# A change to a kernel

A Trainium2 kernel in raw Bass. Each change is traced through the code before it is run; then its result is given, and at the end why.

## The inputs

From the reference program:

~~~python
D_MODEL = 1024
BATCH = 1
SEQ = 256
DEPTH = 2
CHUNK = 64
Q_BLOCK = 128
NORM_EPS = 1e-6
NEG_INF = -1e30
N_EVEN = (DEPTH + 1) // 2
N_ODD = DEPTH // 2
RWKV_HEAD_DIM = 64
RWKV_WIDTH = D_MODEL // 2
RWKV_HEADS = RWKV_WIDTH // RWKV_HEAD_DIM
DECAY_LORA = 64
ICLR_LORA = 64
GATE_LORA = 160
RWKV_GN_EPS = 1e-5 * RWKV_HEAD_DIM
RWKV_SPLITS = (RWKV_WIDTH, 2 * RWKV_WIDTH, 3 * RWKV_WIDTH,
               3 * RWKV_WIDTH + DECAY_LORA, 3 * RWKV_WIDTH + DECAY_LORA + ICLR_LORA)
RWKV_COLS = 3 * RWKV_WIDTH + DECAY_LORA + ICLR_LORA + GATE_LORA
S5_WIDTH = D_MODEL - RWKV_WIDTH
S5_GROUP = 16
S5_GROUPS = S5_WIDTH // S5_GROUP
S5_STATE = 64
S5_DT_MIN = 1e-3
S5_DT_MAX = 1e-1
IN_COLS = RWKV_COLS + S5_WIDTH
MIX_WIDTH = RWKV_WIDTH + S5_WIDTH
DIFF_HEAD_DIM = 64
DIFF_V_DIM = 2 * DIFF_HEAD_DIM
DIFF_HEADS = D_MODEL // DIFF_V_DIM
DIFF_WIDTH = DIFF_HEADS * DIFF_V_DIM
MEM_LEN = 256
MEM_HEADS = 4
MEM_HEAD_DIM = D_MODEL // MEM_HEADS
D_FF = 2816
N_EXPERTS = 8
TOP_K = 2
def setup_inputs(seed=0):
    out = dict(first_inputs(seed))
    for name, value in second_inputs(seed + 1).items():
        if name != "x":
            out[name + "_2"] = value
    return out
def setup_inputs(seed=0):
    import zlib
    import numpy as np
    out = dict(_drawn_inputs(seed))
    spreads = {}
    factors = {'norm_xattn': 4.277,
     'norm_mem': 3.4,
     'xa_q_gain': 3.645,
     'xa_k_gain': 3.684,
     'rw_k_k': 7.463,
     's5_lam_re': 200.0,
     's5_b_glu': 2.719,
     'da_lam_q1': 25.817,
     'q_norm_2': 3.664,
     'conv_b_2': 5.832,
     'da_q_gain': 4.366,
     'da_k_gain': 4.727,
     'da_lam_k2': 4.632,
     'da_sub_gain': 4.121,
     'moe_b_router': 16.68}
    for name, (base, spread) in spreads.items():
        noise = np.random.default_rng([zlib.crc32(name.encode()), seed]).standard_normal(out[name].shape)
        drawn = base * np.exp(spread * noise) if base else spread * noise
        out[name] = jnp.asarray(drawn.astype(out[name].dtype))
    for name, factor in factors.items():
        out[name] = (out[name] * factor).astype(out[name].dtype)
    return out
~~~

## The kernel

This version passes the check below. Parts that the changes do not touch are left out, as marked.

~~~python
from contextlib import ExitStack
import numpy as np
import concourse.bass as bass
from concourse import mybir
F32 = mybir.dt.float32
F32R = mybir.dt.float32r
ALU = mybir.AluOpType
ACT = mybir.ActivationFunctionType
AX_X = mybir.AxisListType.X
P = 128
T = 256
TT = T // P
D = 1024
# ... lines 14 to 20 stand in the diff
N_EXPERTS = 8
D_FE = 3584
# ... lines 23 to 26 left out
CROWD = P
LN2 = float(np.log(2.0))
LN_EXP = "natural_log_exp_and_others"
def const_arrays():
# ... lines 31 to 46 left out
    c["slots"] = np.tile(np.arange(T, dtype=f), (P, 1))
    strict = (i[:, None] < i[None, :]).astype(f)
    upto = (i[:, None] <= i[None, :]).astype(f)
    rows = [strict, upto, strict, -upto]
# ... lines 51 to 55 left out
    half = 16
# ... lines 57 to 73 left out
class Signal:
    def __init__(self, sem):
        self.sem, self.base, self.total = sem, 0, 0
    def tick(self, n=1):
        self.total += n
        return n
    def at(self, n):
        return self.base + n
class Chunk:
    def __init__(self, slot, use, src, dst, pos):
        self.slot, self.use, self.src, self.dst, self.pos = slot, use, src, dst, pos
        self.release = None
def build(nc, ins, out, stop):
    with ExitStack() as ctx:
# ... lines 88 to 90 left out
        def sig(name):
            if name not in signals:
                signals[name] = Signal(ctx.enter_context(nc.semaphore(name)))
            return signals[name]
        h = sb("h", DT, T)
# ... lines 96 to 107 stand in the diff
        EPS_COL, ZERO_COL, GN_COL, RS_COL, NLAM, ONE_COL, HALFPI = range(7)
# ... lines 109 to 118 left out
        def take_parts(name, *shape):
            used[0] += -used[0] % 8
            start = used[0]
            take(*shape)
            return nc.alloc_sbuf_tensor_at(name, [P, *shape], F32R, offset=scratch_at + 4 * start)
# ... lines 124 to 127 left out
        landed = [sig(f"landed{i}") for i in range(RING)]
        phases = [0]
        block = ctx.enter_context(nc.Block())
        def end_phase():
            phases[0] += 1
            n = 4 * phases[0]
            for body in (block.tensor, block.vector, block.scalar, block.gpsimd):
                @body
                def _(eng):
                    eng.drain().then_inc(fence.sem, 1)
                    eng.wait_ge(fence.sem, n)
# ... lines 139 to 142 left out
        pos = [0]
# ... lines 144 to 156 left out
        def need(pe, c):
            pe.wait_ge(landed[c.slot].sem, 16 * (c.use + 1))
        def three(pe, dst, l, r, first, last_):
            pe.matmul(dst, l[0], r[0], start=first, stop=False, skip_group_check=True)
            pe.matmul(dst, l[0], r[1], start=False, stop=False, skip_group_check=True)
            return pe.matmul(dst, l[1], r[0], start=False, stop=last_, skip_group_check=True)
        def ordered(eng, s, ins_):
            ins_.then_inc(s.sem, s.tick())
            eng.wait_ge(s.sem, s.total)
        act_own, dve_own = sig("act_own"), sig("dve_own")
        COLS = {}
        loads = []
        at = [0]
# ... lines 170 to 199 left out
        at[0] = 2 * P
# ... lines 201 to 211 left out
        def colv(name, n=1, off=0):
            a = COLS[name] + off
            return col[:, a:a + n]
        W_AT = SCRATCH - 2 * SPLITS * CHUNK
        XP_AT = W_AT - 2 * DT * T
# ... lines 217 to 220 left out
        x_parts = parts_at(XP_AT, "x_parts", 2, DT, T)
        o_parts = parts_at(OP_AT, "o_parts", 2, DT, T)
        x_plain = scratch[:, XP_AT:XP_AT + DT * T].rearrange("p (a b) -> p a b", a=DT)
# ... lines 224 to 227 left out
        def rebase():
            for s in signals.values():
                s.base = s.total
        class Weights:
# ... lines 232 to 244 left out
            def upper(self, act, n):
# ... lines 246 to 248 left out
                act.wait_ge(landed[c.slot].sem, 16 * (c.use + 1))
# ... lines 250 to 253 left out
            def lower(self, dve, n):
# ... lines 255 to 258 left out
                dve.tensor_tensor(self.lo[:, n % SPLITS], ring[:, c.slot], self.hi[:, n % SPLITS].bitcast(F32),
                                  ALU.subtract).then_inc(self.rest.sem, self.rest.tick())
# ... lines 261 to 266 left out
        flow = {}
        x_hi, x_lo, x_squared, x_gathered = sig("x_hi"), sig("x_lo"), sig("x_squared"), sig("x_gathered")
# ... lines 269 to 275 left out
        def tile3(pe, c, a, x, ready=None):
# ... lines 277 to 287 left out
        def rows3(pe, c, t, x, ready=None):
# ... lines 289 to 300 left out
        def x_ready():
# ... lines 302 to 308 stand in the diff
                    pool.wait_ge(x_squared.sem, x_squared.at(n + 1))
                    if n > 1:
# ... lines 311 to 327 stand in the diff
                   .then_inc(x_lo.sem, x_lo.tick())
        def sum_x(pe, full=True, rows=False):
            pe.wait_ge(x_gathered.sem, flow["gathered"])
# ... lines 331 to 336 left out
        def root_x(act, full=True, rows=False, load=False):
# ... lines 338 to 348 left out
            act.wait_ge(act_own.sem, act_own.total)
# ... lines 350 to 356 stand in the diff
            def _(pe):
                for n in range(DT):
                    marks.append(tile3(pe, c0 + n // 2, n % 2 * P, o_parts, ready if n == 0 else None))
# ... lines 360 to 372 left out
            def _(act):
                for n in range(DT):
# ... lines 375 to 380 stand in the diff
        def pairs_and_carry(made, banks, gain, used_up):
# ... lines 382 to 404 left out
        def setup():
# ... lines 406 to 409 left out
            tables = take(5, P)
# ... lines 411 to 413 left out
            consts_in, rows_in, memory_in = sig("consts_in"), sig("rows_in"), sig("memory_in")
            vectors_in, late_in = sig("vectors_in"), sig("late_vectors_in")
            early, late = [c for c in pieces if c[0] < 2 * P], [c for c in pieces if c[0] >= 2 * P]
            turned, moved, cleared = sig("turned"), sig("moved"), sig("cleared")
            @block.gpsimd
            def _(pool):
                pool.memset(tables, 0.0).then_inc(cleared.sem, cleared.tick())
                pool.memset(ones[:], 1.0).then_inc(cleared.sem, cleared.tick())
                for c, v in ((EPS_COL, EPS), (ZERO_COL, 0.0), (GN_COL, 1e-5 * 64), (RS_COL, 9 * LN2), (ONE_COL, 1.0)):
                    pool.memset(misc[:, c:c + 1], v).then_inc(cleared.sem, cleared.tick())
            @block.sync
            def _(sp):
                sp.wait_ge(cleared.sem, cleared.at(1))
                for a, n, off, w, src in early:
                    sp.dma_start(tables[a % P:a % P + n, a // P, off:off + w], src)\
                      .then_inc(vectors_in.sem, vectors_in.tick(16))
            @block.scalar
            def _(act):
                act.dma_start(mrow, ins["mem"][0].rearrange("(t p) d -> p t d", p=P)).then_inc(memory_in.sem, memory_in.tick(16))
                act.dma_start(ident[:], ins["c_ident"]).then_inc(consts_in.sem, consts_in.tick(16))
                act.dma_start(xrow, ins["x"][0].rearrange("(t p) d -> p t d", p=P)).then_inc(rows_in.sem, rows_in.tick(16))
                act.dma_start(half_ones[:], ins["c_half_ones"]).then_inc(consts_in.sem, consts_in.tick(16))
# ... lines 436 to 458 left out
                for i, n in enumerate(("s5_c_re", "s5_c_im")):
                    rows = ins[n][0].rearrange("g i p -> (g i) p").rearrange("(m q) p -> q m p", q=P)
                    for a in range(2):
                        act.dma_start(cn[:, i, :, 64 * a:64 * a + 64], rows).then_inc(s5_in.sem, s5_in.tick(16))
            @block.tensor
            def _(pe):
                pe.wait_ge(consts_in.sem, consts_in.at(32))
                pe.wait_ge(rows_in.sem, rows_in.at(16))
                for i, src in enumerate((xrow, mrow)):
                    if i:
                        pe.wait_ge(moved.sem, moved.at(2))
                    for m in range(DT):
                        n = i * DT + m
                        if n >= 4:
                            pe.wait_ge(dve_own.sem, dve_own.at(n - 3))
# ... lines 474 to 497 left out
        def attend(items, last, on=None):
# ... lines 499 to 507 left out
            turned, moved, mixed, stored = sig("turned"), sig("moved"), sig("mixed"), sig("out_copied")
# ... lines 509 to 681 left out
            def gain(n):
                return colv("xa_q_gain" if n < 8 else "xa_k_gain", 1, 2 * l + n % 2)
            @block.gpsimd
            def _(pool):
                pool.memset(no_bias, 0.0).then_inc(cleared.sem, cleared.tick())
# ... lines 687 to 792 left out
        def up_and_down(xp, acts, c0, free, ready, after=None, wide=False):
# ... lines 794 to 937 left out
        def load_const(dst, name, where=None):
            s_ = sig("consts_in")
            @block.scalar
            def _(act):
                act.dma_start(dst, ins[name]).then_inc(s_.sem, s_.tick(16))
# ... lines 943 to 957 left out
            def _(pool):
                pool.memset(kz, 0.0).then_inc(cleared.sem, cleared.tick())
                pool.wait_ge(consts_in.sem, consts_in.at(16))
                for hd in range(DT):
                    pool.tensor_scalar(bias[:, hd], distance, -8.0 * 2.0 ** (-8.0 * (hd + 1) / DT), None, ALU.mult)\
                        .then_inc(cleared.sem, cleared.tick())
# ... lines 964 to 1092 left out
            def _(dve):
                weights.lower(dve, first_chunk)
                for n in range(DT):
                    carry_lo(dve, n, gain, False)
                for c in range(1, SPLITS):
                    weights.lower(dve, first_chunk + c)
            gather_squares()
        def gather_y(y, wait, lead=None, load=False):
# ... lines 1101 to 1113 left out
            def _(pool):
                for n in range(1, DT - 1):
                    pool.wait_ge(x_squared.sem, x_squared.at(n + 1))
                    if n > 1:
                        pool.wait_ge(x_gathered.sem, x_gathered.at(n - 1))
                    pool.tensor_tensor(x_sum, x_sum, x_sq[:, n % 2], ALU.add).then_inc(x_gathered.sem, x_gathered.tick())
# ... lines 1120 to 1127 left out
            def _(act):
                act.wait_ge(x_summed.sem, x_summed.at(1))
                ordered(act, act_own, act.activation(x_log, bank[7][:, 0:T], ACT.Ln, scale=1.0 / D,
                                                     bias=misc[:, EPS_COL:EPS_COL + 1]))
                act.activation(x_root, x_log, ACT.Exp, scale=-0.5).then_inc(x_rooted.sem, x_rooted.tick())
# ... lines 1133 to 1136 left out
            def _(pe):
                for n in range(DT):
                    marks.append(tile3(pe, c0 + n // 2, n % 2 * P, o_parts, ready if n == 0 else None))
            @block.vector
            def _(dve):
                for n in range(DT):
                    dve.wait_ge(tiles_done.sem, marks[n])
                    dve.tensor_copy(y[:, n], bank[(first + n) % 4][:, 0:T]).then_inc(evicted.sem, evicted.tick())
                    if n % 2 and n < DT - 1:
                        weights.lower(dve, c0 + n // 2 + SPLITS)
# ... lines 1147 to 1151 left out
            def _(dve):
                for b in range(4):
                    dve.wait_ge(tiles_done.sem, made[b])
                    dve.tensor_copy(y[:, 2 * b:2 * b + 2], bank[4 + b][:, :].rearrange("p (a b) -> p a b", a=2))\
                       .then_inc(h_new.sem, h_new.tick())
# ... lines 1157 to 1178 left out
            def _(dve):
                weights.lower(dve, left)
# ... lines 1181 to 1197 left out
            def _(act):
                for n in range(DT):
                    act.wait_ge(added.sem, added.at(n + 1))
                    act.activation(sq[:, n], h[:, n], ACT.Square).then_inc(squared.sem, squared.tick())
            @block.tensor
            def _(pe):
                for n in range(DT):
                    pe.wait_ge(squared.sem, squared.at(n + 1))
                    mm = pe.matmul(bank[6][:, 0:T], ones[:], sq[:, n], start=n == 0, stop=n == DT - 1)
                mm.then_inc(summed.sem, summed.tick())
# ... lines 1208 to 1269 left out
            def _(act):
                act.dma_start(row_f, ins["b_f_2"][l:l + 1].to_broadcast([P, 6])).then_inc(consts_in.sem, consts_in.tick(16))
# ... lines 1272 to 1299 left out
            def _(pool):
                pool.memset(spread, 0.0).then_inc(cleared.sem, cleared.tick())
# ... lines 1302 to 1658 left out
            def _(pool):
                for i in range(FT):
                    rest_of_act(pool, i, prod, acts)
# ... lines 1662 to 1954 left out
                def o(i_):
                    ordered(dve, dve_own, i_)
# ... lines 1957 to 2066 left out
        def rwkv(y, v0, mixed, late, plan_):
# ... lines 2068 to 2085 left out
            def _(pool):
                pool.memset(resets, 1.0).then_inc(reset_in.sem, reset_in.tick())
                pool.wait_ge(reset_in.sem, reset_in.at(1))
                pool.memset(resets.rearrange("p j (c t) -> p j c t", c=CH)[:, :, :, 0:1], 0.0)\
                    .then_inc(reset_in.sem, reset_in.tick())
# ... lines 2091 to 2198 left out
                def o(i_):
                    ordered(dve, dve_own, i_)
# ... lines 2201 to 2429 left out
            def _(act):
# ... lines 2431 to 2457 left out
                act.activation(ot[:, :, P:T], four(bank[1][:, :]), ACT.Copy).then_inc(o_ready.sem, o_ready.tick())
# ... lines 2459 to 2520 left out
            def _(dve):
# ... lines 2522 to 2543 left out
                            rest(j - 1)
# ... lines 2545 to 2552 stand in the diff
            xt_parts = [take_parts("xt_hi", TT, D),
                        nc.alloc_sbuf_tensor_at("xt_lo", [P, TT, D], F32R, offset=memn_at)]
            minus = take_parts("minus", P)
# ... lines 2556 to 2564 stand in the diff
            routing = used[0]
# ... lines 2566 to 2615 stand in the diff
            def _(dve):
                def o(i_):
                    ordered(dve, dve_own, i_)
                def wide(v_):
                    return v_[:, :, None].to_broadcast([P, TT, E])
                def first_of(hit, src, dst):
                    o(dve.tensor_tensor(eq, src, wide(hit), ALU.is_equal))
                    for t in range(TT):
# ... lines 2624 to 2636 stand in the diff
                    o(dve.scalar_tensor_tensor(out=lg[:, t], in0=bank[4 + t][:, 0:E], scalar=x_col[:, 2 * t:2 * t + 1],
# ... lines 2638 to 2644 left out
                dve.tensor_tensor(pick, one, two, ALU.add).then_inc(chosen.sem, chosen.tick())
# ... lines 2646 to 2649 left out
                o(dve.tensor_tensor(gates, one, wide(top[:, 5]), ALU.mult))
# ... lines 2651 to 2666 stand in the diff
            gt = take(TT, T)
# ... lines 2668 to 2674 left out
            ye_parts = take_parts("ye_parts", 2, D)
# ... lines 2676 to 2682 stand in the diff
            scaled_slot, to_token = take(TT, T), take(TT, T)
            release(rooms)
            weight_hi = take_parts("weight_hi", AHEAD, CHUNK)
            weight_lo = take_parts("weight_lo", AHEAD, CHUNK)
            pos[0] += -pos[0] % RING
            use0 = list(slot_use)
            srcs = []
# ... lines 2690 to 2693 left out
            for a in range(0, D_FE, 512):
                for w_ in (wg, wu):
                    for k in (0, 4):
                        srcs.append(lambda e, a=a, k=k, w_=w_: w_[:, e, k:k + 4, a:a + 512])
            for k in range(0, ET, 2):
# ... lines 2699 to 2707 stand in the diff
                sig(n) for n in ("moe_gathered", "moe_fetched", "moe_tokens_lo", "moe_gate_turned", "moe_gate_copied", "moe_done"))
# ... lines 2709 to 2711 left out
            g_ready, g_gathered, g_fetched, g_gate_in, g_gate_out, g_gated, g_multiplied, g_done, g_y_out, g_back, g_added = (
# ... lines 2713 to 2719 stand in the diff
                   g_multiplied: ET, g_done: 2 * ET + ET // 2, g_y_out: 1, g_back: 4, g_added: 4}
            def wait(eng, s_, e, n):
                eng.wait_ge(s_.sem, e * per[s_] + (s_.base + n))
# ... lines 2723 to 2730 stand in the diff
                for e in range(E):
                    body(e, e % 2, e == 0, e == E - 1)
            def make_slots(dve, pair):
# ... lines 2734 to 2752 stand in the diff
                wait(pe, g_ready, e, 1)
# ... lines 2754 to 2818 left out
            def expert_gates(dve, e):
                all_slots(dve, e)
                for i in range(ET):
# ... lines 2822 to 2825 left out
                    if i % 4 == 3:
                        dve.sem_inc(weights_lo.sem, 4)
                for i in range(ET // 2):
                    wait(dve, g_done, e, 2 * ET + i + 1)
                    dve.sem_inc(weights_lo.sem, 1)
# ... lines 2831 to 2836 left out
            def slot(m, odd):
                return (m + NC * odd) % AHEAD
# ... lines 2839 to 2849 stand in the diff
                        for t in range(TT):
# ... lines 2851 to 2857 stand in the diff
                        mm = pe.matmul(dst[:, q * T:(q + 1) * T], ye_parts[:, c_, (2 * b + q) * P:(2 * b + q + 1) * P],
                                       from_slot[:], start=c_ == 0, stop=c_ == 1)
                mm.then_inc(back.sem, 1)
            def leave(pe, e):
                for half in range(2):
                    wait(pe, y_out, e, half + 1)
# ... lines 2864 to 2873 stand in the diff
                        wait(pe, gate_out, e, 1)
# ... lines 2875 to 2879 left out
                def body(e, odd, first, last):
                    pair_wait(pe, tokens_lo, e // 2, 4)
                    pair_wait(pe, fetched, e // 2, 5)
                    for b in range(NB):
                        for which in range(2):
                            if b >= 2 and which == 0:
                                wait(pe, multiplied, e, b - 1)
                            for half in range(2):
                                m = 4 * b + 2 * which + half
                                wait(pe, weights_lo, e, m + 1)
# ... lines 2890 to 2896 stand in the diff
                                leave(pe, e - 1)
# ... lines 2898 to 2909 left out
                    for i in range(ET // 2):
                        m = UP + i
                        wait(pe, weights_lo, e, m + 1)
# ... lines 2913 to 2922 left out
                        if i == 4 and odd and not last:
# ... lines 2924 to 2931 stand in the diff
                wait(pe, y_rest, E - 1, 2)
# ... lines 2933 to 2959 stand in the diff
                        if m < UP and m % 4 == 1:
# ... lines 2961 to 2963 left out
                            if b == 0:
                                pair_wait(act, fetched, e // 2, 5)
                            act.activation(sg[:, b % 2], bank[2 * b % 4][:, :], ACT.Silu, scale=share[:, odd, 1:2])\
                               .then_inc(gated.sem, 1)
# ... lines 2968 to 2976 stand in the diff
                                   .then_inc(y_out.sem, 1)
# ... lines 2978 to 2982 left out
                        if m in turned_:
                            j = turned_[m]
                            wait(act, acts_turned, e, j + 1)
                            act.activation(acts_parts[:, 0, 4 * j:4 * j + 4],
# ... lines 2987 to 3012 stand in the diff
                    for m in range(NC):
                        if m < UP and m % 4 == 3:
# ... lines 3015 to 3044 left out
                for b in range(4):
# ... lines 3046 to 3059 stand in the diff
                with act.Else():
                    with act.Fori(0, E) as e:
# ... lines 3062 to 3072 stand in the diff
                s_.tick(E * n)
            for s_, n in of_pair.items():
                s_.tick(E // 2 * n)
            free_base = weights_lo.base
# ... lines 3077 to 3093 stand in the diff
        board_rows = nc.dram_tensor("bias_rows", (P, 6, 384), F32, kind="Internal").ap()
        setup()
        k0, v0, p_ = layer0_mixer()
        ready = cross_attention(0, {"q": p_["q0"]}, (k0, v0))
        out_and_carry(p_["o0"], ready, lambda n: colv("norm_ffn", 1, n))
        swiglu(p_, lambda n: colv("norm_mix", 1, DT + n))
# ... lines 3100 to 3107 stand in the diff
            ready = hybrid(l, p_, l > 0)
            y = scratch[:, 0:DT * T].rearrange("p (a b) -> p a b", a=DT)
# ... lines 3110 to 3118 left out
        def _(sp):
            last = [(None, None)] * RING
            for c in plan:
# ... lines 3122 to 3124 left out
                if last[c.slot][0] is not None:
                    sp.wait_ge(*last[c.slot])
                sp.dma_start(c.dst, c.src).then_inc(landed[c.slot].sem, 16)
# ... lines 3128 to 3150 left out
~~~

## The check

Each version is built for the chip and then run in the instruction-level simulator with its race detector on. The run must end, and the outputs must be finite and agree with the reference within bounds. A version can fail by a data race, a semaphore race, a deadlock, NaN or inf, wrong values, a read of memory that it has not written, or a refusal by the build. The simulator fills memory that was never written with NaN and refuses most reads of bytes that still belong to an earlier tile. The race detector takes semaphore waits and drains, with what follows from them, as order. Queue order serves between TensorE's matmuls and transposes, except in the row-tile case below; on another engine it does not order a compute instruction's write after an earlier compute instruction's read, whatever the distance. It also counts as data races, when nothing orders them, two engines on one PSUM bank and 32-partition quadrant, reads included; two matmuls from different row tiles of one tiling mode into one bank and quadrant; and two Pool instructions in which different Q7 cores both read or both write the same 16 partitions, the cores being counted from each operand's start partition. A wait on an engine's compute instruction covers its earlier compute instructions. Most reads of SBUF or PSUM bytes last written under another tensor's name are refused, padding included.

## Change 1, to the kernel above

~~~diff
--- before.py
+++ after.py
@@ -14,7 +14,7 @@
 DT = D // P
 EPS = 1e-6
 LAMBDA_INIT = 0.8 - 0.6 * float(np.exp(-0.3))
-RING = 6
+RING = 7
 CHUNK = 2048
 D_FF = 2816
 FT = D_FF // P
@@ -96,12 +96,13 @@
         memn = sb("memn", DT, T)
         memn_at = nc.sbuf_base - 4 * DT * T
         ring = sb("ring", RING, CHUNK)
+        ring_at = nc.sbuf_base - 4 * RING * CHUNK
         col = sb("col", 5 * P)
         ident = sb("ident", P)
         ones = sb("ones", P)
         half_ones = sb("half_ones", P)
         misc = sb("misc", 16)
-        SCRATCH = 35648
+        SCRATCH = 33600
         scratch = sb("scratch", SCRATCH)
         scratch_at = nc.sbuf_base - 4 * SCRATCH
         bank = [ctx.enter_context(nc.psum_tensor(f"bank{i}", [P, 512], F32)) for i in range(8)]
@@ -302,7 +303,7 @@
             base = flow["x_lo"]
             return lambda k: (x_lo.sem, base + k + 1)
         def gather_squares():
-            flow["x_lo"], flow["gathered"] = x_lo.base, x_gathered.base + DT - 1
+            flow["x_hi"], flow["x_lo"], flow["gathered"] = x_hi.base, x_lo.base, x_gathered.base + DT - 1
             @block.gpsimd
             def _(pool):
                 for n in range(1, DT):
@@ -311,17 +312,14 @@
                         pool.wait_ge(x_gathered.sem, x_gathered.at(n - 1))
                     pool.tensor_tensor(x_sum, x_sum, x_sq[:, n % 2], ALU.add).then_inc(x_gathered.sem, x_gathered.tick())
         def carry_hi(act, n, gain, plain):
-            if not plain:
-                act.activation(x_parts[:, 0, n], h[:, n], ACT.Copy, scale=gain(n)).then_inc(x_hi.sem, x_hi.tick())
+            act.activation(x_plain[:, n] if plain else x_parts[:, 0, n], h[:, n], ACT.Copy, scale=gain(n))\
+               .then_inc(x_hi.sem, x_hi.tick())
         def carry_square(act, n):
             if n >= 3:
                 act.wait_ge(x_gathered.sem, x_gathered.at(n - 2))
             act.activation(x_sq[:, n % 2] if n else x_sum, h[:, n], ACT.Square).then_inc(x_squared.sem, x_squared.tick())
         def carry_lo(dve, n, gain, plain):
-            if plain:
-                dve.wait_ge(x_squared.sem, x_squared.at(n + 1))
-                dve.tensor_scalar(x_plain[:, n], h[:, n], gain(n), None, ALU.mult).then_inc(x_lo.sem, x_lo.tick())
-            else:
+            if not plain:
                 dve.wait_ge(x_hi.sem, x_hi.at(n + 1))
                 dve.scalar_tensor_tensor(out=x_parts[:, 1, n], in0=h[:, n], scalar=gain(n),
                                          in1=x_parts[:, 0, n].bitcast(F32), op0=ALU.mult, op1=ALU.subtract)\
@@ -350,7 +348,7 @@
             for n, (log, _, dst) in enumerate(ends):
                 i_ = act.activation(dst, log, ACT.Exp, scale=-0.5)
             i_.then_inc(x_rooted.sem, x_rooted.tick())
-        def out_and_carry(c0, ready, gain, plain=False):
+        def out_and_carry(c0, ready, gain, plain=False, early=None):
             rebase()
             marks, first = [], tile_no[0]
             @block.tensor
@@ -375,6 +373,8 @@
                     act.wait_ge(evicted.sem, first + n + 1)
                     carry_hi(act, n, gain, plain)
                     carry_square(act, n)
+                    if n == 0 and early is not None:
+                        early(act)
                     if n % 2:
                         weights.upper(act, c0 + n // 2 + SPLITS)
             gather_squares()
@@ -2545,8 +2545,7 @@
                 rest(3)
                 weights.lower(dve, c0 + 2)
             pairs_and_carry(made, obank, lambda n: colv("norm_xattn", 1, n), [c0 + b + SPLITS for b in range(4)])
-        def moe():
-            rebase()
+        def moe(c0, o_ready, gain):
             release(0)
             E = N_EXPERTS
             mark = used[0]
@@ -2556,9 +2555,7 @@
             slots, before = take(T), take(P)
             wr, lg, row_b = take(DT, E), take(TT, E), take(E)
             eq, one, two, two_l = (take(TT, E) for _ in range(4))
-            pick_, gates_, place_ = take(TT, E + 1), take(TT, E + 1), take(TT, E + 1)
-            pick, gates, place = (v_[:, :, 0:E] for v_ in (pick_, gates_, place_))
-            scaled_gates = take(TT, E + 1)
+            pick, gates, place, scaled_gates = (take(TT, E) for _ in range(4))
             choice, share = take(TT, 2, 2), take(2, 2)
             count, crowd = take(E), take(E)
             top = take(8, TT)
@@ -2566,50 +2563,45 @@
             x, row_l = x_plain, take(E)
             assert used[0] <= NORM_AT
             consts_in = sig("consts_in")
-            ready = x_ready()
-            @block.gpsimd
-            def _(pool):
-                for v_ in (pick_, gates_, place_, scaled_gates):
-                    pool.memset(v_[:, :, E:E + 1], 0.0)
-            load_const(slots, "c_slots")
-            load_const(before, "c_before")
-            load_const(wr, "router_view")
-            load_const(row_b[0:1], "moe_b_router")
+            def tables(act):
+                for dst, name in ((wr, "router_view"), (row_b[0:1], "moe_b_router"), (before, "c_before"), (slots, "c_slots")):
+                    act.dma_start(dst, ins[name]).then_inc(consts_in.sem, consts_in.tick(16))
+            out_and_carry(c0, o_ready, gain, True, tables)
+            arrived = flow["x_hi"]
+            rebase()
             turned, copied, routed, chosen, placed = (sig(n) for n in ("turned", "copied", "routed", "chosen", "placed"))
-            rested = sig("scaled")
+            rested, crowd_known, counted = sig("scaled"), sig("moe_crowd"), sig("moe_counted")
             @block.tensor
             def _(pe):
-                pe.wait_ge(*ready(DT - 1))
+                pe.wait_ge(consts_in.sem, consts_in.total)
+                pe.matmul(bank[6][:, 0:E], ones[0:1, :], row_b[0:1, :], start=True, stop=True)
+                for k in range(DT):
+                    pe.wait_ge(x_hi.sem, arrived + k + 1)
+                    for t in range(TT):
+                        mm = pe.matmul(bank[4 + t][:, 0:E], x[:, k, t * P:(t + 1) * P], wr[:, k], start=k == 0,
+                                       stop=k == DT - 1)
+                mm.then_inc(routed.sem, routed.tick())
+                sum_x(pe, full=False, rows=True)
                 for n in range(4):
                     t, half = divmod(n, 2)
                     for m in range(4):
                         mm = pe.transpose(bank[n][:, m * P:(m + 1) * P], x[:, 4 * half + m, t * P:(t + 1) * P], ident[:])
                     mm.then_inc(turned.sem, turned.tick())
-                pe.wait_ge(consts_in.sem, consts_in.total)
-                pe.matmul(bank[6][:, 0:E], ones[0:1, :], row_b[0:1, :], start=True, stop=True)
-                for t in range(TT):
-                    for k in range(DT):
-                        mm = pe.matmul(bank[4 + t][:, 0:E], x[:, k, t * P:(t + 1) * P], wr[:, k], start=k == 0,
-                                       stop=k == DT - 1)
-                    mm.then_inc(routed.sem, routed.tick())
-                sum_x(pe, full=False, rows=True)
                 pe.wait_ge(chosen.sem, chosen.at(1))
-                pe.wait_ge(rested.sem, rested.at(4))
                 pe.matmul(bank[6][:, 0:E], before, pick[:, 0], start=True, stop=True)
                 pe.matmul(bank[7][:, 0:E], ones[:], pick[:, 0], start=True, stop=False)
                 pe.matmul(bank[7][:, 0:E], before, pick[:, 1], start=False, stop=True)
                 for t in range(TT):
-                    mm = pe.matmul(bank[0][:, 0:E], ones[:], pick[:, t], start=t == 0, stop=t == TT - 1)
+                    mm = pe.matmul(bank[5][:, 0:E], ones[:], pick[:, t], start=t == 0, stop=t == TT - 1)
                 mm.then_inc(placed.sem, placed.tick())
             @block.scalar
             def _(act):
-                act.wait_ge(consts_in.sem, consts_in.total)
+                root_x(act, full=False, rows=True)
                 for n in range(4):
                     t, half = divmod(n, 2)
                     act.wait_ge(turned.sem, turned.at(n + 1))
                     act.activation(xt_parts[0][:, t, half * 512:(half + 1) * 512], bank[n][:, :], ACT.Copy)\
                        .then_inc(copied.sem, copied.tick())
-                root_x(act, full=False, rows=True)
                 act.wait_ge(chosen.sem, chosen.at(1))
                 act.activation(top[:, 3], top[:, 2], ACT.Exp).then_inc(chosen.sem, chosen.tick())
             @block.vector
@@ -2624,13 +2616,7 @@
                         o(dve.tensor_tensor_scan(two_l[:, t], ones[:, 0:E], eq[:, t], 0.0, ALU.mult, ALU.add))
                     o(dve.scalar_tensor_tensor(out=dst, in0=two_l, scalar=1.0, in1=eq, op0=ALU.is_le, op1=ALU.mult))
                 dve.tensor_scalar(minus[:], ident[:], -1.0, None, ALU.mult)
-                for n in range(4):
-                    t, half = divmod(n, 2)
-                    c_ = slice(half * 512, (half + 1) * 512)
-                    dve.wait_ge(copied.sem, copied.at(n + 1))
-                    dve.tensor_tensor(xt_parts[1][:, t, c_], bank[n][:, :], xt_parts[0][:, t, c_].bitcast(F32), ALU.subtract)\
-                       .then_inc(rested.sem, rested.tick())
-                dve.wait_ge(routed.sem, routed.at(TT))
+                dve.wait_ge(routed.sem, routed.at(1))
                 o(dve.tensor_copy(row_l, bank[6][:, 0:E]))
                 dve.wait_ge(x_rooted.sem, x_rooted.at(1))
                 for t in range(TT):
@@ -2651,16 +2637,13 @@
                 o(dve.tensor_tensor(two, two, wide(top[:, 6]), ALU.mult))
                 o(dve.tensor_tensor(gates, gates, two, ALU.add))
                 rows_root = x_col[:, 0:4].rearrange("p (t two) -> p t two", two=2)[:, :, 0:1]
-                o(dve.tensor_tensor(scaled_gates[:, :, 0:E], gates, rows_root.to_broadcast([P, TT, E]), ALU.mult))
+                o(dve.tensor_tensor(scaled_gates, gates, rows_root.to_broadcast([P, TT, E]), ALU.mult))
                 for q in range(2):
                     dve.tensor_copy(choice[:, :, q, 1:2], rows_root)
                 dve.wait_ge(placed.sem, placed.at(1))
                 for t in range(TT):
-                    dve.tensor_copy(place[:, t], bank[6 + t][:, 0:E])
-                o(dve.tensor_scalar(count, bank[0][:, 0:E], float(CROWD), None, ALU.is_gt))
-                o(dve.tensor_reduce(crowd[:, 1:2], count, AX_X, ALU.max))
-                dve.tensor_copy(crowd[:, 0:1].bitcast(mybir.dt.int32), crowd[:, 1:2])
-            end_phase()
+                    dve.tensor_copy(place[:, t], bank[6 + t][:, 0:E]).then_inc(counted.sem, counted.tick())
+                dve.tensor_scalar(count, bank[5][:, 0:E], float(CROWD), None, ALU.is_gt).then_inc(counted.sem, counted.tick())
             release(routing)
             to_slot = take_parts("to_slot", TT, T)
             gt_at = used[0]
@@ -2676,7 +2659,9 @@
             both = used[0]
             xg, acts = take(DT, T), take(ET, T)
             release(both)
-            xg_parts = take_parts("xg_parts", 2, DT, T)
+            ROUND = RING - 1
+            xg_parts = [take_parts("xg_hi", DT, T),
+                        nc.alloc_sbuf_tensor_at("xg_lo", [P, DT, T], F32R, offset=ring_at + 4 * ROUND * CHUNK)]
             acts_parts = take_parts("acts_parts", 2, ET, P)
             AHEAD = 4
             rooms = used[0]
@@ -2699,9 +2684,9 @@
                 srcs.append(lambda e, k=k: wd[:, e, k:k + 2, :])
             NC = len(srcs)
             UP = 4 * NB
-            assert NC % RING == 0
-            per_slot = NC // RING
-            views = [ring[:, m % RING, :].rearrange("p (a b) -> p a b", a=4 if m < UP else 2) for m in range(NC)]
+            assert NC % ROUND == 0
+            per_slot = NC // ROUND
+            views = [ring[:, m % ROUND, :].rearrange("p (a b) -> p a b", a=4 if m < UP else 2) for m in range(NC)]
             one_hot, weights_hi, weights_lo, y_left, y_rest = (
                 sig(n) for n in ("moe_one_hot", "moe_weights_hi", "moe_weights_lo", "moe_y_left", "moe_y_rest"))
             gathered, fetched, tokens_lo, gate_in, gate_out, done = (
@@ -2713,7 +2698,7 @@
                 sig("any_" + n) for n in ("ready", "gathered", "fetched", "gate_turned", "gate_copied", "gated", "multiplied",
                                           "done", "y_copied", "back", "added"))
             g_one_hot = sig("any_one_hot")
-            of_pair = {one_hot: 1, gathered: 8, fetched: 5, tokens_lo: 4}
+            of_pair = {one_hot: 1, gathered: 9, fetched: 5, tokens_lo: 4}
             per = {weights_hi: NC, weights_lo: NC, gate_in: 1, gate_out: 1, done: NC,
                    gated: NB, multiplied: NB, acts_turned: NB, acts_hi: NB, acts_lo: NB, y_out: 2, y_left: 2, y_rest: 2,
                    back: 4, added: 4, g_one_hot: 1, g_ready: 1, g_gathered: 8, g_fetched: 8, g_gate_in: 1, g_gate_out: 1, g_gated: ET,
@@ -2723,8 +2708,8 @@
             def pair_wait(eng, s_, pair, n):
                 eng.wait_ge(s_.sem, s_.base + pair * of_pair[s_] + n)
             def chunk_in(eng, e, m, next_=0):
-                s_ = m % RING
-                eng.wait_ge(landed[s_].sem, e * (16 * per_slot) + 16 * (use0[s_] + m // RING + 1 + next_ * per_slot))
+                s_ = m % ROUND
+                eng.wait_ge(landed[s_].sem, e * (16 * per_slot) + 16 * (use0[s_] + m // ROUND + 1 + next_ * per_slot))
             def crowded(eng):
                 return eng.value_load(crowd[0:1, 0:1].bitcast(mybir.dt.int32), min_val=0, max_val=1)
             def experts(eng, body):
@@ -2734,19 +2719,19 @@
                 for q in range(2):
                     e = 2 * pair + q
                     for t in range(TT):
-                        dve.tensor_scalar(to_slot[:, t, q * P:(q + 1) * P], slots[:, 0:P], place_[:, t, e:e + 1],
-                                          pick_[:, t, e:e + 1], ALU.is_equal, ALU.mult)
+                        dve.tensor_scalar(to_slot[:, t, q * P:(q + 1) * P], slots[:, 0:P], place[:, t, e:e + 1],
+                                          pick[:, t, e:e + 1], ALU.is_equal, ALU.mult)
                         i_ = dve.tensor_scalar(choice[:, t, q, 0:1], ones[:, 0:1], scaled_gates[:, t, e:e + 1], None, ALU.mult)
                 i_.then_inc(one_hot.sem, 1)
             def all_slots(dve, e):
                 for t in range(TT):
-                    i_ = dve.tensor_scalar(to_slot[:, t], slots, place_[:, t, bass.ds(e, 1)], pick_[:, t, bass.ds(e, 1)],
+                    i_ = dve.tensor_scalar(to_slot[:, t], slots, place[:, t, bass.ds(e, 1)], pick[:, t, bass.ds(e, 1)],
                                            ALU.is_equal, ALU.mult)
                 i_.then_inc(g_one_hot.sem, 1)
                 wait(dve, g_one_hot, e, 1)
                 for t in range(TT):
                     dve.tensor_scalar(scaled_slot[:, t], to_slot[:, t].bitcast(F32), choice[:, t, 0, 1:2], None, ALU.mult)
-                    i_ = dve.tensor_scalar(to_token[:, t], to_slot[:, t].bitcast(F32), gates_[:, t, bass.ds(e, 1)], None,
+                    i_ = dve.tensor_scalar(to_token[:, t], to_slot[:, t].bitcast(F32), gates[:, t, bass.ds(e, 1)], None,
                                            ALU.mult)
                 i_.then_inc(g_ready.sem, 1)
             def expert_products(pe, e):
@@ -2839,11 +2824,6 @@
             def tops(m, odd):
                 return [v_[:, slot(m, odd)].rearrange("p (a b) -> p a b", a=4 if m < UP else 2) for v_ in (weight_hi, weight_lo)]
             def gather(pe, c_, banks):
-                if c_ == 0:
-                    for q in range(2):
-                        for t in range(TT):
-                            pe.matmul(bank[7][:, 2 * q:2 * q + 2], to_slot[:, t, q * P:(q + 1) * P].bitcast(F32), choice[:, t, q],
-                                      start=t == 0, stop=t == TT - 1)
                 for b in range(4):
                     for q in range(2):
                         m = 2 * b + q
@@ -2851,7 +2831,25 @@
                             mm = pe.matmul(bank[banks[b]][:, q * T:(q + 1) * T], xt_parts[c_][:, t, m * P:(m + 1) * P],
                                            to_slot[:, t], start=t == 0, stop=t == TT - 1)
                     mm.then_inc(gathered.sem, 1)
-            FREE, FIRST_LO = (0, 1, 2, 3), (4, 5, 6, 0)
+            def shares(pe, b):
+                for q in range(2):
+                    for t in range(TT):
+                        mm = pe.matmul(bank[b][:, 2 * q:2 * q + 2], to_slot[:, t, q * P:(q + 1) * P].bitcast(F32),
+                                       choice[:, t, q], start=t == 0, stop=t == TT - 1)
+                mm.then_inc(gathered.sem, 1)
+            FREE, FIRST_HI = (0, 1, 2, 3), (4, 5, 6, 7)
+            def tokens_in(act, pair, bs, banks, share_bank):
+                for b in bs:
+                    pair_wait(act, gathered, pair, b + 1)
+                    act.activation(xg_parts[0][:, 2 * b:2 * b + 2], bank[banks[b]][:, :].rearrange("p (a b) -> p a b", a=2),
+                                   ACT.Copy).then_inc(fetched.sem, 1)
+                if 3 in bs:
+                    pair_wait(act, gathered, pair, 5)
+                    act.activation(share, bank[share_bank][:, 0:4].rearrange("p (a b) -> p a b", a=2), ACT.Copy)\
+                       .then_inc(fetched.sem, 1)
+            def upper(act, e, m, odd, next_=0):
+                chunk_in(act, e, m, next_)
+                act.activation(weight_hi[:, slot(m, odd + next_)], ring[:, m % ROUND], ACT.Copy).then_inc(weights_hi.sem, 1)
             def to_tokens(pe, b, dst):
                 for q in range(2):
                     for c_ in range(2):
@@ -2864,10 +2862,6 @@
                     pe.matmul(bank[4 + half][:, :], minus[:], ye_parts[:, 0, half * 512:(half + 1) * 512], start=False,
                               stop=True, skip_group_check=True).then_inc(y_left.sem, 1)
             def pe_fast(pe):
-                pair_wait(pe, one_hot, 0, 1)
-                gather(pe, 0, FREE)
-                pair_wait(pe, fetched, 0, 2)
-                gather(pe, 1, FIRST_LO)
                 def turn(e, i):
                     wait(pe, multiplied, e, i + 1)
                     if i == 1:
@@ -2890,7 +2884,7 @@
                                 w = tops(m, odd)
                                 for kk in range(4):
                                     k = 4 * half + kk
-                                    mm = three(pe, bank[(2 * b + which) % 4][:, :], [xg_parts[:, c_, k, odd * P:(odd + 1) * P] for c_ in range(2)],
+                                    mm = three(pe, bank[(2 * b + which) % 4][:, :], [x_[:, k, odd * P:(odd + 1) * P] for x_ in xg_parts],
                                                [v_[:, kk] for v_ in w], k == 0, k == DT - 1)
                                 mm.then_inc(done.sem, 1)
                             if b == 0 and which == 0 and not first:
@@ -2924,8 +2918,9 @@
                             pair_wait(pe, one_hot, e // 2 + 1, 1)
                             wait(pe, acts_lo, e, NB - 1)
                             gather(pe, 0, FREE)
+                            shares(pe, 7)
                         if i == 8 and odd and not last:
-                            pair_wait(pe, fetched, e // 2 + 1, 5)
+                            pair_wait(pe, fetched, e // 2 + 1, 4)
                             gather(pe, 1, FREE)
                 experts(pe, body)
                 leave(pe, E - 1)
@@ -2933,27 +2928,13 @@
                 for b in range(4):
                     to_tokens(pe, b, bank[b][:, :])
             def act_fast(act):
-                def upper(e, m, odd, next_=0):
-                    chunk_in(act, e, m, next_)
-                    act.activation(weight_hi[:, slot(m, odd + next_)], ring[:, m % RING], ACT.Copy)\
-                       .then_inc(weights_hi.sem, 1)
-                def tokens_in(pair, bs):
-                    for b in bs:
-                        pair_wait(act, gathered, pair, b + 1)
-                        if b == 0:
-                            act.activation(share, bank[7][:, 0:4].rearrange("p (a b) -> p a b", a=2), ACT.Copy)\
-                               .then_inc(fetched.sem, 1)
-                        act.activation(xg_parts[:, 0, 2 * b:2 * b + 2], bank[b][:, :].rearrange("p (a b) -> p a b", a=2),
-                                       ACT.Copy).then_inc(fetched.sem, 1)
                 def rest_of_y(e):
                     for half in range(2):
                         wait(act, y_left, e, half + 1)
                         act.activation(ye_parts[:, 1, half * 512:(half + 1) * 512], bank[4 + half][:, :], ACT.Copy)\
                            .then_inc(y_rest.sem, 1)
-                upper(0, 0, 0)
-                tokens_in(0, range(4))
-                for m in range(1, AHEAD):
-                    upper(0, m, 0)
+                for m in range(2, AHEAD):
+                    upper(act, 0, m, 0)
                 def body(e, odd, first, last):
                     for m in range(NC):
                         wait(act, done, e, m + 1)
@@ -2968,9 +2949,9 @@
                         if m == 2 and not first:
                             rest_of_y(e - 1)
                         if m + AHEAD < NC:
-                            upper(e, m + AHEAD, odd)
+                            upper(act, e, m + AHEAD, odd)
                         elif not last:
-                            upper(e, m + AHEAD - NC, odd, 1)
+                            upper(act, e, m + AHEAD - NC, odd, 1)
                         if m == NC - 1:
                             for half in range(2):
                                 act.activation(ye_parts[:, 0, half * 512:(half + 1) * 512], bank[4 + half][:, :], ACT.Copy)\
@@ -2987,26 +2968,26 @@
                                            bank[6 + j % 2][:, :].rearrange("p (a b) -> p a b", b=P), ACT.Copy)\
                                .then_inc(acts_hi.sem, 1)
                         if m in (UP + 5, UP + 6) and odd and not last:
-                            tokens_in(e // 2 + 1, (0, 1) if m == UP + 5 else (2, 3))
+                            tokens_in(act, e // 2 + 1, (0, 1) if m == UP + 5 else (2, 3), FREE, 7)
                 experts(act, body)
                 rest_of_y(E - 1)
             def dve_fast(dve):
                 def lower(e, m, odd, next_=0):
                     wait(dve, weights_hi, e, m + 1 + next_ * NC)
                     at_ = slot(m, odd + next_)
-                    dve.tensor_tensor(weight_lo[:, at_], ring[:, m % RING], weight_hi[:, at_].bitcast(F32), ALU.subtract)\
+                    dve.tensor_tensor(weight_lo[:, at_], ring[:, m % ROUND], weight_hi[:, at_].bitcast(F32), ALU.subtract)\
                        .then_inc(weights_lo.sem, 1)
                 def tokens_rest(pair, bs, banks):
                     for b in bs:
-                        pair_wait(dve, gathered, pair, 4 + b + 1)
-                        dve.tensor_copy(xg_parts[:, 1, 2 * b:2 * b + 2], bank[banks[b]][:, :].rearrange("p (a b) -> p a b", a=2))\
+                        pair_wait(dve, gathered, pair, 5 + b + 1)
+                        dve.tensor_copy(xg_parts[1][:, 2 * b:2 * b + 2], bank[banks[b]][:, :].rearrange("p (a b) -> p a b", a=2))\
                            .then_inc(tokens_lo.sem, 1)
                 def add_back(e, g_, src, n):
                     wait(dve, back, e, n)
                     dve.tensor_tensor(h[:, 2 * g_:2 * g_ + 2], src.rearrange("p (a b) -> p a b", a=2),
                                       h[:, 2 * g_:2 * g_ + 2], ALU.add).then_inc(added.sem, 1)
                 lower(0, 0, 0)
-                tokens_rest(0, range(4), FIRST_LO)
+                tokens_rest(0, range(4), FREE)
                 for m in range(1, AHEAD):
                     lower(0, m, 0)
                 def body(e, odd, first, last):
@@ -3046,14 +3027,27 @@
                     add_back(E, b, bank[b][:, :], b - 3)
             @block.tensor
             def _(pe):
+                pair_wait(pe, one_hot, 0, 1)
+                gather(pe, 0, FIRST_HI)
+                pair_wait(pe, fetched, 0, 1)
+                shares(pe, FIRST_HI[0])
+                pe.wait_ge(rested.sem, rested.at(4))
+                gather(pe, 1, FREE)
+                pe.wait_ge(crowd_known.sem, crowd_known.at(1))
                 many = crowded(pe)
                 with pe.If(many == 0):
                     pe_fast(pe)
                 with pe.Else():
+                    pair_wait(pe, fetched, 0, 5)
                     with pe.Fori(0, E) as e:
                         expert_products(pe, e)
             @block.scalar
             def _(act):
+                act.wait_ge(turned.sem, turned.at(4))
+                for m in range(2):
+                    upper(act, 0, m, 0)
+                tokens_in(act, 0, range(4), FIRST_HI, FIRST_HI[0])
+                act.wait_ge(crowd_known.sem, crowd_known.at(1))
                 many = crowded(act)
                 with act.If(many == 0):
                     act_fast(act)
@@ -3062,11 +3056,23 @@
                         expert_copies(act, e)
             @block.vector
             def _(dve):
+                dve.wait_ge(counted.sem, counted.at(3))
+                make_slots(dve, 0)
+                ordered(dve, dve_own, dve.tensor_reduce(crowd[:, 1:2], count, AX_X, ALU.max))
+                dve.tensor_copy(crowd[:, 0:1].bitcast(mybir.dt.int32), crowd[:, 1:2]).then_inc(crowd_known.sem, crowd_known.tick())
+                for n in range(4):
+                    t, half = divmod(n, 2)
+                    c_ = slice(half * 512, (half + 1) * 512)
+                    dve.wait_ge(copied.sem, copied.at(n + 1))
+                    dve.tensor_tensor(xt_parts[1][:, t, c_], bank[n][:, :], xt_parts[0][:, t, c_].bitcast(F32), ALU.subtract)\
+                       .then_inc(rested.sem, rested.tick())
+                dve.wait_ge(crowd_known.sem, crowd_known.at(1))
                 many = crowded(dve)
                 with dve.If(many == 0):
-                    make_slots(dve, 0)
                     dve_fast(dve)
                 with dve.Else():
+                    dve.wait_ge(weights_hi.sem, weights_hi.base + 2)
+                    pair_wait(dve, gathered, 0, 9)
                     with dve.Fori(0, E) as e:
                         expert_gates(dve, e)
             for s_, n in per.items():
@@ -3077,17 +3083,17 @@
             def loads(sp, last):
                 for n in range(E * NC):
                     e, m = divmod(n, NC)
-                    if n >= RING:
-                        sp.wait_ge(weights_lo.sem, free_base + n - RING + 1)
+                    if n >= ROUND:
+                        sp.wait_ge(weights_lo.sem, free_base + n - ROUND + 1)
                     elif last[m][0] is not None:
                         sp.wait_ge(*last[m])
-                    sp.dma_start(views[m], srcs[m](e)).then_inc(landed[m % RING].sem, 16)
-                for m in range(NC - RING, NC):
-                    last[m % RING] = (weights_lo.sem, free_base + (E - 1) * NC + m + 1)
+                    sp.dma_start(views[m], srcs[m](e)).then_inc(landed[m % ROUND].sem, 16)
+                for m in range(NC - ROUND, NC):
+                    last[m % ROUND] = (weights_lo.sem, free_base + (E - 1) * NC + m + 1)
+                last[ROUND] = (weights_lo.sem, free_base + E * NC)
             plan.append(loads)
-            for s_ in range(RING):
+            for s_ in range(ROUND):
                 slot_use[s_] += E * per_slot
-            pos[0] += E * NC
             end_phase()
             release(mark)
         board = nc.dram_tensor("bias_board", (6, 384), F32, kind="Internal").ap()
@@ -3100,8 +3106,7 @@
         ready = diff_mixer(p_)
         out_and_carry(p_["da_o"], ready, lambda n: colv("norm_xattn", 1, DT + n))
         ready = cross_attention(1, {"q": p_["q1"], "k": p_["kv1"], "v": p_["kv1"] + 4})
-        out_and_carry(p_["o1"], ready, lambda n: colv("norm_ffn", 1, DT + n), plain=True)
-        moe()
+        moe(p_["o1"], ready, lambda n: colv("norm_ffn", 1, DT + n))
         plans = [hybrid_chunks(l) for l in range(2)]
         enter(lambda n: colv("ln_mix_pre_2", 1, n), plans[0]["c"])
         for l, p_ in enumerate(plans):
~~~

### Trace

1. The hunks in order.
- RING 6→7, `ring_at` added, SCRATCH 35648→33600.
- `gather_squares` records `flow["x_hi"]`. In the plain case `carry_hi` writes `x_plain` and `carry_lo` writes nothing.
- `out_and_carry` takes `early`, called on ScalarE at n==0.
- `moe` now calls `out_and_carry`. The pad columns and the Pool memsets go, and the table DMAs move early.
- PE order becomes row bias, router (banks 4, 5, 6), `sum_x`, transposes (banks 0-3). Counts go to bank 5.
- ScalarE runs `root_x` first. DVE's xt_lo subtraction moves later, `counted` and `crowd_known` are new, and `end_phase` goes.
- ROUND=6, `xg_lo` sits in ring slot 6, `gathered` is 9 per pair, and `shares` and `tokens_in` are split out.
- The preludes before `If`, the waits in `Else`, `loads`, `last[ROUND]` and `pos` also change.

2. Space. The ring gains 2048 words and scratch loses 2048. `xg_parts` leaves 2048 words of scratch, and four [2,9] buffers become [2,8], 8 words less. The MoE total falls by at least the shrinkage. Other phases also lose 2048 words, and their sums are in left-out lines. `xg_lo` needs DT*T = 2048 words, exactly one slot at `ring_at + 4*6*2048`.

3. Does PE read `x` late enough? `carry_hi` ticks `x_hi` eight times from the base saved by `gather_squares`. PE waits `arrived + k + 1`, k = 0, 3, 7 giving +1, +4, +8, and `arrived` is captured before the second `rebase`. The k=7 wait also implies ScalarE passed `evicted` for all eight tiles, so banks 0-3 are free for the transposes.

4. The early table DMAs land in scratch words near 2176-2650. Could attention still use them? At n==0 ScalarE has passed `evicted.sem, first + n + 1`, which follows PE's first output tile. That tile contracts over all of `o_parts`, so attention's producers are behind it. PE waits `consts_in.total`, which covers all four DMAs, before the bias matmul. DVE reads `slots` only after `routed`, which follows that wait.

5. Banks in routing. DVE reads banks 6, 4 and 5 before `chosen` 1, and PE writes 6, 7 and 5 after `chosen` 1. The removed `rested` wait guarded bank 0; the counts now use bank 5, whose logits are already consumed. `routed` ticks once, on the last router matmul, and `routed.at(1)` matches. `root_x` needs only `sum_x`, which precedes the transposes, so no cycle forms.

6. Without the fence, is xt_hi complete when `gather(pe, 0, FIRST_HI)` starts after only `one_hot`? ScalarE issues its four copies, then `top[:, 3]` Exp with a `chosen` tick. The gates depend on that value and `one_hot` follows the gates. DVE's wait for the second tick lies in left-out lines, but the Exp result is its input. A wait on that Exp covers the copies.

7. DVE prelude. `place` ticks `counted` twice and `count` once; `counted.at(3)` precedes `make_slots` and the reduce. Bank reads of 5, 6 and 7 are thus finished before `one_hot`, and PE may write 4-7. `to_slot` lies over `row_l`, but `row_l` is read under `o(...)`, which waits. `choice` column 1 is written earlier on DVE, so `one_hot` covers it for `shares`.

8. First pair by numbers. PE makes `gathered` 1-4 in banks 4-7. ScalarE copies bank 4, `fetched` 1. PE waits 1, writes shares to bank 4, `gathered` 5. ScalarE finishes banks 5-7, waits 5, copies the share, `fetched` 5. DVE subtracts from banks 0-3 after each `copied`, giving `rested` 4. PE waits 4 and gathers into 0-3, `gathered` 6-9. `tokens_rest` waits 5+b+1 = 6..9. PE's first expert waits `tokens_lo` 4 and `fetched` 5 before writing bank 0. All counts fit, and no engine waits for one that needs it.

9. Later pairs. At i==4 PE gathers into 0-3, then puts shares in bank 7. `acts_lo` NB-1 = 6 covers j=5, the last turn in bank 7. ScalarE takes b=0,1 at m=UP+5, then b=2,3 and the share at UP+6. At i==8 PE waits for 4 of 5 copies, precisely the four from banks 0-3. The next expert waits 5, protecting bank 7. For pair 3, `gathered` ends at 36 = 4·9. ScalarE reads its own `share` behind `pair_wait(act, fetched, e // 2, 5)`.

10. Early `weight_hi` slots 0, 1 may lie over `x_plain`. `turned.at(4)` comes after the router reads and every transpose, since matmuls complete in issue order (the Trainium skill's TensorE page). Could they lie over `x_col`, which DVE still reads? NORM_AT is in left-out lines; nothing printed puts it there. Uppers 0, 1 then 2, 3 leave `weights_hi` counting 1..4, in order.

11. Ring arithmetic. NB=7, UP=28, ET=28, NC = 28+14 = 42, and 42 % 6 = 0 with per_slot 7. `pos` is a multiple of 7, so the next plan starts at slot 0 and dropping the `pos` advance is consistent. Slots 0-5 get use +56, slot 6 none, matching its landed count. DMA n=6 waits `weights_lo` 1, and n=335 waits 330.

12. Who frees slot 6? Its old chunk was split by DVE before PE used it, and DVE later waits on PE before writing `xg_lo`. Afterwards `last[ROUND]` waits weights_lo E·42. The last lower needed `weights_hi`, whose ScalarE instruction waited for done of m=37, past the last reader of `xg_lo` (m=27). The next DMA writes under the name `ring`. `lower` reads all of `ring[:, c.slot]`, so a partial chunk first into slot 6 would expose `xg_lo` bytes. The chunk list is left out, and nothing shows a partial chunk as the seventh chunk.

13. Slow path. `scaled_slot` may lie under `weight_hi`; DVE waits `weights_hi` 2. `to_slot` is rewritten after `gathered` 9. PE waits `fetched` 5 before reusing banks. The pad column went: `bass.ds(e, 1)` with e from `Fori(0, E)` ends at 7, within E=8. `crowd` is loaded by all three engines only after `crowd_known` 1.

14. Weighing. No fault is established. The riskiest new access is `xg_lo` in ring slot 6, closed by `last[ROUND] = (weights_lo.sem, free_base + E * NC)`, and next the fence-free gather, closed by `one_hot` following the Exp. What remains open is unseen layout and chunk order. The forecast is a pass.

Verdict before the run: it passes the check (chance of passing: 75 in 100).

### Result

The version passed the check. It also gave the right result on a Trainium2 chip.

## Why change 1 passed

A near version failed with a data race:

~~~text
RaceCondition: Single-core race (core 0)
READ(scratch) without proper synchronization with prior op WRITE(scratch) which is DVE instruction #1024, but this READ is only synchronized with DVE instructions through #1021.
Prior Instruction I-9546 : DVE TensorCopy wait:S[placed]>=1 out=[dt.float32@scratch_set+2744:[[33600, 128], [1, 8]]] in=[dt.float32@bank6_set:[[512, 128], [1, 8]]] 
[cut]
~~~

From that version to this one:

~~~diff
--- before.py
+++ after.py
@@ -2643,5 +2643,5 @@
                 dve.wait_ge(placed.sem, placed.at(1))
                 for t in range(TT):
-                    dve.tensor_copy(place[:, t], bank[6 + t][:, 0:E])
+                    dve.tensor_copy(place[:, t], bank[6 + t][:, 0:E]).then_inc(counted.sem, counted.tick())
                 dve.tensor_scalar(count, bank[5][:, 0:E], float(CROWD), None, ALU.is_gt).then_inc(counted.sem, counted.tick())
             release(routing)
@@ -3039,4 +3039,5 @@
                     pe_fast(pe)
                 with pe.Else():
+                    pair_wait(pe, fetched, 0, 5)
                     with pe.Fori(0, E) as e:
                         expert_products(pe, e)
@@ -3056,6 +3057,6 @@
             @block.vector
             def _(dve):
+                dve.wait_ge(counted.sem, counted.at(3))
                 make_slots(dve, 0)
-                dve.wait_ge(counted.sem, counted.at(1))
                 ordered(dve, dve_own, dve.tensor_reduce(crowd[:, 1:2], count, AX_X, ALU.max))
                 dve.tensor_copy(crowd[:, 0:1].bitcast(mybir.dt.int32), crowd[:, 1:2]).then_inc(crowd_known.sem, crowd_known.tick())
@@ -3072,4 +3073,5 @@
                 with dve.Else():
                     dve.wait_ge(weights_hi.sem, weights_hi.base + 2)
+                    pair_wait(dve, gathered, 0, 9)
                     with dve.Fori(0, E) as e:
                         expert_gates(dve, e)
~~~

Removing `end_phase()` between routing and the experts is where this could most easily have broken. In the kernel before the change, its drain and fence stood between the `place` copies and `make_slots`. Now both sit on VectorE with no fence between them, and `make_slots` takes `place[:, t, e:e + 1]` as a scalar operand.

The near version issued `make_slots(dve, 0)` first and waited `counted.at(1)` only afterwards. Its message names DVE #1024, the copy from bank6 to scratch+2744. Counting the printed takes from scratch 0 puts `place` at word 2744. The reader is cut; likely it is the first `tensor_scalar` of `make_slots`, ordered only through #1021, likely the `scaled_gates` write under `o(...)`.

Here each copy ticks `counted`, `count` adds the third, and `dve.wait_ge(counted.sem, counted.at(3))` stands before `make_slots`. The deciding rule, that queue order alone does not serve on this engine, comes from the check and the message. The Trainium skill's VectorE page agrees that a same-engine read after write needs a semaphore. It also measured that one intervening VectorE op removes the stale read, and such ops stand between here, so harm on a chip is unclear (the near version is not run there).

The two added `Else` waits are not what this message concerns.

The trace in hindsight. Step 7 holds the deciding fact, "`counted.at(3)` precedes `make_slots` and the reduce", but uses it for PSUM bank reads and never states that `make_slots` reads `place` on the same engine with the fence gone. Step 14 ranks `xg_lo` in ring slot 6 riskiest; the near run shows an easier break in the `place` handover.

Recounted and right: NC = 28 + 14 = 42, `gathered` 4·9 = 36, DMA 335 waiting for 330, uses +56 on slots 0-5.

Steps 2, 6, 10 and 12 rested partly on left-out lines: the other phases' space, DVE's wait for the second `chosen`, NORM_AT, and the chunk order after `xg_lo`. The pass settles these for the paths the check ran; whether it took the crowded `Else` path of step 13 is not shown.

To carry over. When a phase fence is removed, list the VectorE results that the next VectorE code reads, scalar operands included, and check that a semaphore wait stands before the first read rather than after it.
